# Three-branch token mixer followed by a product-key expert feed-forward layer

A Trainium2 kernel in Tile, and a series of changes to it. Each change is traced through the code, then its result is given.

`trunk` takes 1024 tokens in four parts of 256 through three mixing branches (`sb`, `ns`, `hg`), a gated merge and an expert layer; the parts in `DENSE` run that layer as matmuls over 128 expert blocks, the other two by gathered rows. Projections split each F32 operand into a high and a low F16 half and run three matmuls per 128-row slice into a `ps_mm` bank. Branch work is a list of `items`, each run in four staggered stages, while each `Piece` outside `ending` is emitted either when its `before` falls due, with its `deps` first, or earlier when a DVE or PE load budget allows. The order in which the Python code emits instructions is the program order, from which the framework derives the waits between engines that data dependencies need. Tiles come from tagged pools with a fixed number of slots, and the routing weights of the `DENSE` parts go through `stage` tiles to `d_G` in DRAM.

## The inputs

The reference program's inputs, by name, type and shape:

~~~text
x: float32 [1, 1024, 1024]
norm_mix: float32 [1, 1024]
norm_ffn: float32 [1, 1024]
w_in: float32 [1, 1024, 7960]
nsa_w_cmp_k: float32 [1, 2048, 64]
nsa_w_cmp_v: float32 [1, 2048, 64]
nsa_cmp_pe: float32 [1, 32, 64]
hgrn_norm: float32 [1, 512]
hgrn_lower_bounds: float32 [1, 512]
w_branch_sb: float32 [1, 512, 1024]
w_branch_nsa: float32 [1, 512, 1024]
w_branch_hgrn: float32 [1, 512, 1024]
w_out: float32 [1, 1024, 1024]
peer_w_q: float32 [1, 1024, 1024]
peer_sub_keys: float32 [1, 2, 128, 64]
peer_u: float32 [1, 16384, 1024]
peer_v: float32 [1, 16384, 1024]
norm_final: float32 [1024]
~~~

## The kernel

This version passes the check below. Parts that the changes do not touch are left out, as marked.

~~~python
import math
from contextlib import ExitStack
import numpy as np
import concourse.bass as bass
import concourse.tile as tile
from concourse import mybir
from concourse._compat import with_exitstack
F32 = mybir.dt.float32
F16 = mybir.dt.float16
BF16 = mybir.dt.bfloat16
I32 = mybir.dt.int32
U32 = mybir.dt.uint32
U8 = mybir.dt.uint8
AF = mybir.ActivationFunctionType
ALU = mybir.AluOpType
AX = mybir.AxisListType
PSUM = bass.MemoryType.PSUM
RPE, RDVE, REND, PD = 3.5, 3.0, 5.0, 1.2
PACE0, PACE, PB = 135, 420, 3.0
TP, LEAD = 3, 3
EVERY = 2
RB, WB, AT, ZB, TB = 5, 4, 8, 2, 3
T = 1024
D = 1024
TH = 512
NEGB = -(2.0 ** 100)
LOG_EXP = "natural_log_exp_and_others"
SW, SH, SH2, SM_ = 2.0 ** 9, 2.0 ** 6, 2.0 ** 3, 2.0 ** 3
SO = (2.0 ** 5, 2.0 ** 4, 2.0)
PS = 1.0 / (SW * SH)
EPS = 1e-6
SGT, SA = 2.0 ** 10, 2.0 ** 4
NEXP = 16384
TOPK = 16
SLOPES = [2.0 ** -(h + 1) for h in range(8)]
B_SBQ, B_SBK, B_SBV, B_NQ, B_NKV, B_NG = 0, 4, 8, 12, 16, 22
B_HQ, B_HF, B_HI, B_HG, B_MG, B_WO, B_PQ = 23, 27, 31, 35, 39, 63, 71
NBLK = 79
class Part:
    def __init__(self, i, t0, n):
        self.i, self.t0, self.n = i, t0, n
        self.nt, self.ti0 = n // 128, t0 // 128
        self.first, self.last = t0 == 0, t0 + n == T
PARTS = [Part(i, i * 256, 256) for i in range(4)]
DENSE = PARTS[1:3]
TD = DENSE[0].t0
@with_exitstack
def trunk(ctx: ExitStack, tc: tile.TileContext, a: dict, out: bass.AP):
    nc = tc.nc
    V, S, G, P = nc.vector, nc.scalar, nc.gpsimd, nc.tensor
    cst = ctx.enter_context(tc.tile_pool(name="cst", bufs=1))
    sm = ctx.enter_context(tc.tile_pool(name="sm", bufs=2))
    hpl = ctx.enter_context(tc.tile_pool(name="hpl", bufs=1))
    gat = ctx.enter_context(tc.tile_pool(name="gat", bufs=1))
    drm = ctx.enter_context(tc.tile_pool(name="drm", bufs=1, space=bass.MemoryType.DRAM))
    htp = ctx.enter_context(tc.tile_pool(name="htp", bufs=2))
    wpl = ctx.enter_context(tc.tile_pool(name="wpl", bufs=2))
    w4 = ctx.enter_context(tc.tile_pool(name="w4", bufs=4))
    wk = ctx.enter_context(tc.tile_pool(name="wk", bufs=1))
    ps_mm = ctx.enter_context(tc.tile_pool(name="ps_mm", bufs=2, space=PSUM))
    mix = ExitStack()
    per = mix.enter_context(tc.tile_pool(name="per", bufs=1))
    w2 = mix.enter_context(tc.tile_pool(name="w2", bufs=1))
    ps_z = mix.enter_context(tc.tile_pool(name="ps_z", bufs=ZB, space=PSUM))
    ps_tr = mix.enter_context(tc.tile_pool(name="ps_tr", bufs=TB, space=PSUM))
    ps_ov = mix.enter_context(tc.tile_pool(name="ps_ov", bufs=6 - ZB - TB, space=PSUM))
    mixing = [True]
    def log_exp():
        tc.keep_in_program_order(S.preload_act_table_set(LOG_EXP))
    def load(t, src):
        nc.sync.dma_start(t, src)
        return t
    def W4(name, shape=(128, 1024), dt=F32):
        return w4.tile(list(shape), dt, tag="w4", name=name)
    def W2(name, shape=(128, 512), dt=F32, tag="at", bufs=AT):
        return (wk if tag in ("at", "pre", "sg") else w2).tile(list(shape), dt, tag=tag, name=name, bufs=bufs)
    def PT(shape, name):
        if mixing[0]:
            return ps_tr.tile(list(shape), F32, tag="tr", name=name)
        return ps_mm.tile(list(shape), F32, tag="mm", name=name)
    def PRE(name, pt):
        return W2(name, (128, pt.n), tag="pre", bufs=3)
    def WT(name, pt, c, shape=(128, 1024), dt=F32):
        return wk.tile(list(shape), dt, tag=f"o{c}", name=name, bufs=1) if pt.last else W4(name, shape, dt)
    def SM(name, shape, dt=F32, bufs=None):
        return sm.tile(list(shape), dt, tag="sm" + name.split("_")[0], name=name, bufs=bufs)
# ... lines 87 to 89 left out
    packed = load(cst.tile([128, 273], F32, name="packed"), a["c_packed"])
    ident, rowv, iota16 = packed[:, 0:128], packed[:, 128:129], packed[:, 129:145]
    forced = packed[:, 145:273].rearrange("p (a b) -> p a b", a=8)
    small = load(cst.tile([128, 40], F32, name="small"), a["small"])
    peT, hnorm, hlb = small[:, 0:32], small[:, 32:36], small[:, 36:40]
    identb = cst.tile([128, 128], BF16, name="identb")
    V.tensor_copy(identb, ident)
    ones = cst.tile([128, 128], F32, name="ones")
    G.memset(ones, 1.0)
    zero1 = cst.tile([128, 1], F32, name="zero1")
    G.memset(zero1, 0.0)
    eps1 = cst.tile([128, 1], F32, name="eps1")
    G.memset(eps1, EPS)
    sbmask = cst.tile([128, 128], BF16, name="sbmask")
    G.memset(sbmask, 0.0)
    G.affine_select(out=sbmask, in_=sbmask, compare_op=ALU.is_gt, fill=NEGB, base=-127, pattern=[[1, 128]], channel_multiplier=1)
    cmask = cst.tile([128, 128], BF16, name="cmask")
    G.memset(cmask, 0.0)
    G.affine_select(out=cmask, in_=cmask, compare_op=ALU.is_ge, fill=NEGB, base=0, pattern=[[-1, 128]], channel_multiplier=1)
    nslope = cst.tile([128, 8], F32, name="nslope")
    for h in range(8):
        G.memset(nslope[:, h:h + 1], -SLOPES[h])
    lvmask = cst.tile([128, 7, 64], U8, name="lvmask")
    iota16r = cst.tile([128, 16, 8], F16, name="iota16r")
    iorep = cst.tile([128, 128, 4], F16, name="iorep")
    dwin = cst.tile([128, 384], F32, name="dwin")
    keys = cst.tile([128, 256], F32, name="keys")
# ... lines 117 to 124 left out
    lt = cst.tile([128, 4], F32, name="lt")
    V.tensor_tensor(lt, hlb, hlb, op=ALU.subtract)
    S.activation(lt, lt, AF.Exp)
    lr = cst.tile([128, 4], F32, name="lr")
    V.reciprocal(lr, lt)
    V.tensor_tensor(lt, lt, lr, op=ALU.mult)
    lower = cst.tile([128, 4], F32, name="lower")
    V.tensor_tensor(lower, lt, lt, op=ALU.subtract)
    olower = cst.tile([128, 4], F32, name="olower")
    V.tensor_scalar(olower, lower, -1.0, 1.0, op0=ALU.mult, op1=ALU.add)
    kwin = per.tile([64, 2, 512], F32, name="kwin")
    ksel = per.tile([81, 2, T], F32, name="ksel")
    vsel = per.tile([128, 8, 128], F32, name="vsel")
    vwin = per.tile([128, 4, 128], F32, name="vwin")
    kcT = per.tile([64, 2, 64], F32, name="kcT")
    vcT = per.tile([64, 2, 64], F32, name="vcT")
    V.memset(kcT, 0.0)
    V.memset(vcT, 0.0)
    xhist = per.tile([128, 2, 16], F32, name="xhist")
    hgS = [per.tile([128, 128], F32, name=f"hgS{h}") for h in range(4)]
    for h in range(4):
        V.memset(hgS[h], 0.0)
    def dram(name, shape, dt=F32):
        return drm.tile(list(shape), dt, name=name)
# ... lines 149 to 156 left out
    def split(hi, lo, src, scale):
        S.activation(hi, src, AF.Copy, scale=scale)
        V.scalar_tensor_tensor(lo, in0=src, scalar=scale, in1=hi, op0=ALU.mult, op1=ALU.subtract)
    def rms_scale(src, name, junk, tg=""):
# ... lines 161 to 173 left out
        V.tensor_tensor(u, u, ms, op=ALU.mult)
        V.tensor_scalar(u, u, -0.5, 1.5, op0=ALU.mult, op1=ALU.add)
        V.tensor_tensor(y, y, u, op=ALU.mult)
        return y
    def load_w(blk, name, pt, br=False):
        nk = 4 if br else 8
        w = wpl.tile([128, 2, nk, 128], F16, tag="wp", name=f"w_{name}", bufs=WB)
        key = (br, blk)
        if pt.first:
            raw = gat.tile([128, nk, 128], F32, tag="rows", name=f"wr_{name}", bufs=RB)
            nc.sync.dma_start(raw, (a["wbr"] if br else a["wblk"])[blk])
            split(w[:, 0], w[:, 1], raw, SW)
            d_w[key] = dram(f"dw{int(br)}_{blk}", (128, 2, nk, 128), F16)
            nc.sync.dma_start(d_w[key], w)
        else:
            nc.sync.dma_start(w, d_w[key])
        return w[:, 0], w[:, 1]
    def mm3(ps, w, act, nk):
        wh, wl = w
        ah, al = act
        n = 3 * nk
        i = 0
        for k in range(nk):
            for l, r in ((wh, ah), (wh, al), (wl, ah)):
                P.matmul(ps, l[:, k, :], r[:, k, :], start=(i == 0), stop=(i == n - 1))
                i += 1
    def proj(blk, act, name, pt):
        w = load_w(blk, name, pt)
        ps = ps_mm.tile([128, TH], F32, tag="mm", name=f"pj_{name}")[:, 0:pt.n]
        mm3(ps, w, act, 8)
        return ps
    def transposed(src, name, pre=False):
        n = src.shape[1]
        if pre:
            tr = ps_mm.tile([128, TH], F32, tag="mm", name=f"tr_{name}")
        else:
            tr = PT([128, TH], f"tr_{name}")
        for c in range(0, n, 128):
            P.transpose(tr[:, c:c + 128], src[:, c:c + 128], ident)
        return tr[:, 0:n]
    gbc = {}
    def norm_rows(xt, gname, nm, ht=None):
        ht = W4(f"ht_{nm}") if ht is None else ht
        y = rms_scale(xt, nm, ht)
        V.scalar_tensor_tensor(ht, in0=xt, scalar=y, in1=gbc[gname], op0=ALU.mult, op1=ALU.mult)
        return ht
    def norm_cols(ht, hh, hl, tl, kk, scale, nm):
        trv = transposed(ht[:, kk * 512:(kk + 1) * 512], f"{nm}_{kk}").rearrange("p (k t) -> p k t", k=4)
        split(hh[:, kk * 4:kk * 4 + 4, tl * 128:(tl + 1) * 128], hl[:, kk * 4:kk * 4 + 4, tl * 128:(tl + 1) * 128], trv, scale)
    h2 = hpl.tile([128, 2, 8, TH], F16, tag="h2", name="h2", bufs=1)
    spread = {}
    hTs, outs = {}, {}
    own_h2 = {}
    def h2_cols(pt):
        if pt.last:
            if not own_h2:
                own_h2[0] = htp.tile([128, 2, 8, pt.n], F16, tag="hT", name="h2_last")
            return own_h2[0][:, 0], own_h2[0][:, 1]
        c = (pt.t0 - TD) % TH
        return h2[:, 0, :, c:c + pt.n], h2[:, 1, :, c:c + pt.n]
    def branch_out(pt, br):
        if (pt.i, br) not in outs:
            ob = wk.tile([128, 2, 4, pt.n], F16, tag=f"o{br}", name=f"o{br}_{pt.i}", bufs=1)
            outs[pt.i, br] = (ob[:, 0], ob[:, 1])
        return outs[pt.i, br]
    class Piece:
        def __init__(self, fn, after=-10, before=1 << 30, deps=(), vector=False):
            self.fn, self.after, self.before, self.deps, self.done, self.vector = fn, after, before, list(deps), False, vector
        def ready(self, t):
            return self.after <= t - 4 and all(d.done or d.ready(t) for d in self.deps)
        def emit(self, t):
            if not self.done:
                for d in self.deps:
                    d.emit(t)
# ... lines 248 to 250 left out
    def norm_pieces(pt):
        nm = f"n{pt.i}"
        ht = {}
        def rows(tl):
            if tl == 0:
                t = htp.tile([128, 2, 8, pt.n], F16, tag="hT", name=f"hT{pt.i}")
                hTs[pt.i] = (t[:, 0], t[:, 1])
                gbc["norm_mix"] = load(W4(f"gm{pt.i}"), a["norm_mix"].to_broadcast([128, D]))
            r0 = pt.t0 + tl * 128
            xt = load(W4(f"x_{pt.i}_{tl}"), a["x"][r0:r0 + 128, :])
            ht[tl] = norm_rows(xt, "norm_mix", f"{nm}_{tl}")
        def both():
            t = htp.tile([128, 2, 8, pt.n], F16, tag="hT", name=f"hT{pt.i}")
# ... lines 264 to 268 left out
        if pt.first:
            return [both] + [lambda tl=tl, kk=kk: norm_cols(ht[tl], *hTs[pt.i], tl, kk, SH, f"{nm}_{tl}") for tl in range(pt.nt) for kk in range(2)]
        fns = []
        for tl in range(pt.nt):
            fns.append(lambda tl=tl: rows(tl))
            fns += [lambda tl=tl, kk=kk: norm_cols(ht[tl], *hTs[pt.i], tl, kk, SH, f"{nm}_{tl}") for kk in range(2)]
        return fns
    def sb_pieces(p, pt, st):
        nm = f"sb{p}_{pt.i}"
        o0, o1 = T - pt.t0 - pt.n, T - pt.t0
        def keep(t, d):
            if not pt.first:
                nc.sync.dma_start(t[:, o1:T], d[:, o1:T])
            if not pt.last:
                nc.sync.dma_start(d[:, o0:o1], t[:, o0:o1])
        def pq():
            ps = proj(B_SBQ + p, hTs[pt.i], f"q_{nm}", pt)
            st["q"] = W2(f"q_{nm}", (128, pt.n), tag="sbq", bufs=1)
            S.activation(st["q"], ps, AF.Copy, scale=0.125 * PS)
        def pk():
            ps = proj(B_SBK + p, hTs[pt.i], f"k_{nm}", pt)
            st["k"] = W2(f"k_{nm}", (128, T), tag="sbk", bufs=2)
            S.activation(st["k"][:, o0:o1][:, ::-1], ps, AF.Copy, scale=PS)
            keep(st["k"], d_k[p])
        def pv():
            ps = proj(B_SBV + p, hTs[pt.i], f"v_{nm}", pt)
            st["vT"] = PRE(f"vT_{nm}", pt)
            S.activation(st["vT"][:, ::-1], ps, AF.Copy, scale=PS)
        def pv2():
            tr = transposed(st["vT"], f"v_{nm}", True)
            st["v"] = W2(f"v_{nm}", (128, T), tag="sbv", bufs=1)
            S.activation(st["v"][:, o0:o1], tr, AF.Copy)
            keep(st["v"], d_v[p])
        return [pq, pk, pv, pv2]
    def sb_items(p, pt, st):
        nm = f"sb{p}_{pt.i}"
        res = []
        def chunk(tl, hh, c0, c1, W):
# ... lines 307 to 309 left out
            def logits():
                z = ps_z.tile([128, 512], F32, tag="z", name=f"z_{un}")
# ... lines 312 to 328 left out
            def turned():
                tr = ps_tr.tile([128, TH], F32, tag="tr", name=f"tra_{un}")
                for c in range(0, n, 128):
                    P.transpose(tr[:, c:c + 128], x["r"][:, c:c + 128], ident)
                x["aT"] = W2(f"aT_{un}")
                S.activation(x["aT"][:, 0:n], tr[:, 0:n], AF.Copy)
            def values():
                if tl == 0 and hh == 0 and c0 == 0:
                    st["ov"] = ps_ov.tile([128, 4, 128], F32, tag="ov", name=f"ov_{nm}")
                for c in range(0, n, 128):
                    vb = r0 + c0 + c
                    P.matmul(st["ov"][:, tl, b:b + 64], x["aT"][:, c:c + 128], st["v"][:, vb + b:vb + b + 64], start=(c0 + c == 0), stop=(c0 + c == W - 128))
            return [logits, weights, turned, values]
        for tl in range(pt.nt):
            W = 128 * (pt.ti0 + tl + 1)
# ... lines 344 to 346 left out
        def out():
            st["o"] = W2(f"o_{nm}", (128, pt.n))
            S.activation(st["o"], st["ov"][:, 0:pt.nt].rearrange("p a b -> p (a b)"), AF.Copy)
        def out2():
            oh, ol = branch_out(pt, 0)
            tr = transposed(st["o"], f"o_{nm}")
            split(oh[:, p, :], ol[:, p, :], tr, SO[0])
        res.append([None, None, out, out2])
        return res
    def nsa_kv_pieces(pt, st):
# ... lines 357 to 361 left out
        def shifted(which, dst, name):
            ps = proj(B_NKV + which, hTs[pt.i], f"{name}_{nm}", pt)
            for g in range(2):
                c = t0 % dst.shape[2]
                S.activation(dst[0:64, g, c:c + n], ps[g * 64:(g + 1) * 64, :], AF.Copy, scale=PS)
        def plain(which, name):
            ps = proj(which, hTs[pt.i], f"{name}_{nm}", pt)
            st[name] = PRE(f"{name}_{nm}", pt)
            S.activation(st[name], ps, AF.Copy, scale=PS)
        def token_major(dst, name):
            tr = transposed(st[name], f"{name}_{nm}", True)
            c = pt.ti0 % dst.shape[1]
            S.activation(dst[:, c:c + pt.nt, :].rearrange("p a b -> p (a b)"), tr, AF.Copy)
        def weights(which):
            st["cw", which] = load(W4(f"cw{which}_{nm}", (128, 16, 64)), a["wcmp"][which])
# ... lines 377 to 397 left out
        def compress(which, dst):
            pk = ps_mm.tile([64, 2, np_], F32, tag="mm", name=f"pk{which}_{nm}")
            for j in range(16):
                P.matmul(pk[:, :, 0:ncb], st["cw", which][:, j, :], st["xp", which][:, j, :, 0:ncb], start=(j == 0), stop=(j == 15))
            V.tensor_copy(dst[:, :, c0:c1], pk[:, :, 0:ncb])
        def turn_values():
            st["vc"] = SM(f"vc_{nm}", [64, 2, 64], bufs=1)
            pv = ps_mm.tile([64, 2, 64], F32, tag="mm", name=f"pvc_{nm}")
# ... lines 406 to 408 left out
            st["base"] = load(per.tile([17, n], F32, tag="base", name=f"base_{nm}"), a["c_base"][:, t0:t0 + n])
        def gates():
            tr = transposed(st["ng"], f"ng_{nm}", True)
            st["gts"] = SM(f"gts_{nm}", [128, pt.nt, 24])
            S.activation(st["gts"], tr.rearrange("p (a b) -> p a b", b=128)[:, :, 0:24], AF.Copy)
# ... lines 414 to 420 left out
        def pq(i):
            if i == 0:
                st["qh"] = W2(f"qh_{gn}", (81, 4, pt.n), tag="qh", bufs=1)
            ps = proj(B_NQ + 2 * g + i, hTs[pt.i], f"nq{i}_{gn}", pt)
            for u in range(2):
                S.activation(st["qh"][0:64, 2 * i + u, :], ps[u * 64:u * 64 + 64, :], AF.Copy, scale=0.125 * PS / SLOPES[4 * g + 2 * i + u])
        return [lambda: pq(0), lambda: pq(1)]
    def nsa_items(g, tl, pt, st, kv):
# ... lines 429 to 433 left out
        def oa():
            return st["og"][:, tl, :].rearrange("p (h d) -> p h d", h=4)
        def c_logits():
# ... lines 437 to 439 left out
            zc = ps_z.tile([128, 4, 64], F32, tag="z", name=f"zc_{tn}")
# ... lines 441 to 453 left out
        def c_norm():
            s, zs = x["s"], x["zs"]
            V.reciprocal(zs, zs)
            if ti == 0:
                V.tensor_scalar(zs, zs, rowv, None, op0=ALU.mult)
            V.tensor_tensor(s, s, zs.unsqueeze(2).to_broadcast([128, 4, 64]), op=ALU.mult)
# ... lines 460 to 472 left out
        def c_rows():
            tr = ps_tr.tile([128, 128], F32, tag="tr", name=f"trs_{tn}")
            P.transpose(tr[0:32, :], x["sel"], ident)
            V.tensor_tensor(st["qh"][64:81, :, ts], kv["base"][:, ts].unsqueeze(1).to_broadcast([17, 4, 128]), tr[0:17, :].unsqueeze(1).to_broadcast([17, 4, 128]), op=ALU.add)
        def c_turn():
            trp = ps_tr.tile([64, 4, 128], F32, tag="tr", name=f"trp_{tn}")
            for i in range(4):
                P.transpose(trp[:, i, :], x["s"][:, i, :], ident)
            x["pT"] = W2(f"pT_{tn}", (64, 4, 128))
            S.activation(x["pT"], trp, AF.Copy)
        def c_values():
            ovc = ps_ov.tile([128, 4, 64], F32, tag="ov", name=f"ovc_{tn}")
            for i in range(4):
                P.matmul(ovc[:, i, :], x["pT"][:, i, :], kv["vc"][:, g, :], start=True, stop=True)
            gv = kv["gts"][:, tl, :].rearrange("p (h c) -> p h c", c=3)[:, 4 * g:4 * g + 4, 0:1]
            V.tensor_tensor(oa(), ovc, gv.to_broadcast([128, 4, 64]), op=ALU.mult)
        res = [[c_logits, c_norm, c_turn, c_values], [None, c_select, None, None], None, [None, None, c_rows, None]]
        sums = {}
        def head(br, i):
            lo = max(0, ti - 2) if br == 2 else 0
            W = (ti - lo + 1) * 128
# ... lines 494 to 499 left out
            def logits():
# ... lines 501 to 505 left out
                for c, (c0, c1) in enumerate(cs):
                    z = ps_z.tile([128, 512], F32, tag="z", name=f"z_{bn}_{c0}")
# ... lines 508 to 526 left out
            def weights():
                for c, e in enumerate(y["e"]):
                    S.activation(e, e, AF.Exp, scale=-1.0, bias=y["nmx"][:, 0:1] if nz == 1 else y["nmx"][:, 2:3], accum_out=sums[br][:, i, c:c + 1])
            def turned():
                y["eT"] = []
                for (c0, c1), e in zip(cs, y["e"]):
                    n = c1 - c0
                    tr = ps_tr.tile([128, TH], F32, tag="tr", name=f"tre_{bn}_{c0}")
# ... lines 535 to 539 left out
            def values():
                if i == 0:
                    sums["ob"] = ps_ov.tile([128, 4, 64], F32, tag="ov", name=f"ob_{bn}")
# ... lines 543 to 563 left out
        if tl == pt.nt - 1:
            def out(cc):
                oh, ol = branch_out(pt, 1)
                tr = ps_tr.tile([128, TH], F32, tag="tr", name=f"tro_{gn}_{cc}")
                for t in range(pt.nt):
                    P.transpose(tr[:, t * 128:(t + 1) * 128], st["og"][:, t, cc * 128:(cc + 1) * 128], ident)
                split(oh[:, 2 * g + cc, :], ol[:, 2 * g + cc, :], tr[:, 0:pt.n], SO[1])
            res.append([None, None, None, lambda: (out(0), out(1))])
        return res
    def hg_pieces(h, pt, st):
        nm = f"hg{h}_{pt.i}"
        n = pt.n
        def pi():
            ps = proj(B_HI + h, hTs[pt.i], f"i_{nm}", pt)
            st["iT"] = PRE(f"iT_{nm}", pt)
            S.activation(st["iT"], ps, AF.Copy, scale=PS)
        def pi2():
            tr = transposed(st["iT"], f"i_{nm}", True)
            st["iv"] = W2(f"iv_{nm}", (128, n), tag="iv", bufs=2)
            S.activation(st["iv"], tr, AF.Copy)
        def pg(i, blk):
            if i == 0:
                st["raw"] = W2(f"raw_{nm}", (128, 3, n), tag="raw", bufs=2)
            ps = proj(blk + h, hTs[pt.i], f"r{i}_{nm}", pt)
            S.activation(st["raw"][:, i], ps, AF.Copy, scale=PS)
        return [pi, pi2, lambda: pg(0, B_HF), lambda: pg(1, B_HQ), lambda: pg(2, B_HG)]
    def hg_items(h, pt, st):
# ... lines 591 to 593 left out
        def chunks(t):
            return t.rearrange("p (c t) -> p c t", c=nt)
        def A2(name, tag, dt=F32):
            return W2(f"{name}_{nm}", (128, n), dt, tag, 1)
# ... lines 598 to 615 left out
        def diagonal():
            x["att"] = att = A2("att", "hga")
            k, q = x["k"], st["raw"][:, 1]
            pa = ps_z.tile([128, 512], F32, tag="z", name=f"pd_{nm}")[:, 0:n]
# ... lines 620 to 623 left out
        def level(lv):
# ... lines 625 to 627 left out
            def halves(t):
                return t.rearrange("p (s u w) -> p s u w", u=2, w=w)
            def spans():
                y["X"] = X = W2(f"X{lv}_{nm}", (128, n))
                b4 = halves(x["b"])
                V.tensor_tensor(halves(X), b4, b4[:, :, 0:1, w - 1:w].to_broadcast([128, ns, 2, w]), op=ALU.subtract)
                S.activation(X, X, AF.Abs)
                S.activation(X, X, AF.Exp, scale=-1.0)
            def products():
                raw = st["raw"]
                kq = bass.AP(tensor=raw.tensor, offset=raw.offset, ap=[list(raw.ap[0]), [2 * w, ns], [n + w, 2], [1, w]])
                X4 = halves(y["X"])
                V.tensor_tensor(X4, X4, kq, op=ALU.mult)
            def matmuls():
                X = y["X"]
                y["pa"] = pa = ps_z.tile([128, 512], F32, tag="z", name=f"pa{lv}_{nm}")[:, 0:n // 2]
# ... lines 644 to 646 left out
            def put():
                att = halves(x["att"])[:, :, 1, :].rearrange("p (c s) w -> p c s w", c=nt)
                mask = lvmask[:, lv, :].rearrange("p (s w) -> p s w", w=w).unsqueeze(1).to_broadcast([128, nt, ns // nt, w])
                V.copy_predicated(att, mask, y["pa"].rearrange("p (c s w) -> p c s w", c=nt, w=w))
# ... lines 651 to 665 left out
        def state():
            b, q, iv = x["b"], st["raw"][:, 1], st["iv"]
            x["ov"] = ov = ps_ov.tile([128, TH], F32, tag="ov", name=f"ov_{nm}")[:, 0:n]
            for c in range(nt):
# ... lines 670 to 672 left out
                pS = ps_tr.tile([128, 128], F32, tag="tr", name=f"pS{c}_{nm}")
                P.matmul(pS, x["kt"][:, cs], iv[:, cs], start=True, stop=True)
                V.scalar_tensor_tensor(hgS[h], in0=hgS[h], scalar=b[:, c * 128 + 127:c * 128 + 128], in1=pS, op0=ALU.mult, op1=ALU.add)
        def squares():
            x["sq"] = W2(f"sq_{nm}", (128, n))
            S.activation(x["sq"], x["ov"], AF.Square)
            x["ss"] = ps_tr.tile([128, TH], F32, tag="tr", name=f"ss_{nm}")[:, 0:n]
            P.matmul(x["ss"], ones, x["sq"], start=True, stop=True)
# ... lines 681 to 688 left out
        return [[decays, diagonal, None, None]] + [level(lv) for lv in range(7)] + [[ends, turn_keys, state, None], [None, None, squares, gated]]
    def gate_pieces(r, pt, st):
        def one(i):
            if i == 0:
                st["mg"] = W2(f"mg{r}_{pt.i}", (128, 6, pt.n), tag="mg", bufs=1)
            j, br = divmod(r * 6 + i, 3)
            ps = proj(B_MG + br * 8 + j, hTs[pt.i], f"mg{br}_{j}_{pt.i}", pt)
            S.activation(st["mg"][:, i], ps, AF.Copy, scale=PS)
        return [lambda i=i: one(i) for i in range(6)]
    def sigmoids(hg, mg, ng):
        work = []
        if hg:
            raw = hg[0]["raw"]
            sg = W2(f"sg_{hg[1]}", (128, 2, raw.shape[2]))
            work += [(raw[:, 0], raw[:, 0]), (sg, raw[:, 1:3])]
        if ng:
            work.append((ng["gts"], ng["gts"]))
        if mg:
            work.append((mg[0]["mg"], mg[0]["mg"]))
        with tc.high_priority():
            for o, x in work:
                tc.keep_in_program_order(S.activation(o, x, AF.Sigmoid))
            log_exp()
        if hg:
            V.tensor_tensor(raw[:, 1:3], raw[:, 1:3], sg, op=ALU.mult)
        if mg:
            nc.sync.dma_start(d_g[mg[1].i % 2][:, mg[2] * 6:mg[2] * 6 + 6, :], mg[0]["mg"])
    def tail_pieces(pt):
        st = {}
        n = pt.n
        def merge(j):
            if j == 0:
                t = htp.tile([128, 2, 8, n], F16, tag="hT", name=f"m{pt.i}")
                st["m"] = (t[:, 0], t[:, 1])
            sg = load(W2(f"sg{j}_{pt.i}", (128, 3, n), tag="sg", bufs=2), d_g[pt.i % 2][:, j * 3:j * 3 + 3, :])
            for br in range(3):
                w = load_w(br * 8 + j, f"b{br}_{j}_{pt.i}", pt, br=True)
                pb = ps_mm.tile([128, TH], F32, tag="mm", name=f"pb{br}_{j}_{pt.i}")[:, 0:n]
                mm3(pb, w, outs[pt.i, br], 4)
                V.scalar_tensor_tensor(sg[:, br], in0=pb, scalar=1.0 / (SW * SO[br]), in1=sg[:, br], op0=ALU.mult, op1=ALU.mult)
                if br:
                    V.tensor_tensor(sg[:, 0], sg[:, 0], sg[:, br], op=ALU.add)
            split(st["m"][0][:, j, :], st["m"][1][:, j, :], sg[:, 0], SM_)
        def wo(j):
            if j == 0:
                both = htp.tile([128, pt.nt, D], F32, tag="hT", name=f"x2_{pt.i}") if pt.last else None
                st["x2"] = [load(both[:, tl] if pt.last else W4(f"x2_{pt.i}_{tl}"), a["x"][pt.t0 + tl * 128:pt.t0 + (tl + 1) * 128, :]) for tl in range(pt.nt)]
            ps = proj(B_WO + j, st["m"], f"wo{j}_{pt.i}", pt)
            st["y", j] = PRE(f"y{j}_{pt.i}", pt)
            S.activation(st["y", j], ps, AF.Copy, scale=1.0 / (SW * SM_))
        def wo2(j):
            tr = transposed(st["y", j], f"wo{j}_{pt.i}")
            for tl in range(pt.nt):
                xv = st["x2"][tl][:, j * 128:(j + 1) * 128]
                V.tensor_tensor(xv, xv, tr[:, tl * 128:(tl + 1) * 128], op=ALU.add)
        def norm(tl):
            if tl == 0:
                gbc["norm_ffn"] = load(WT(f"gf{pt.i}", pt, 1), a["norm_ffn"].to_broadcast([128, D]))
            nc.sync.dma_start(d_x2[pt.ti0 + tl], st["x2"][tl])
            st["ht"] = norm_rows(st["x2"][tl], "norm_ffn", f"f{pt.i}_{tl}", WT(f"ht_f{pt.i}_{tl}", pt, tl * 2))
            if pt not in DENSE:
                nc.sync.dma_start(d_h2[pt.ti0 + tl], st["ht"])
        def norm2(tl, kk):
            norm_cols(st["ht"], *h2_cols(pt), tl, kk, SH2, f"f{pt.i}_{tl}")
        merges = [lambda j=j: merge(j) for j in range(8)]
        rest = [lambda: wo(0)]
        for j in range(1, 8):
            rest += [lambda j=j: wo(j), lambda j=j: wo2(j - 1)]
        rest.append(lambda: wo2(7))
        for tl in range(pt.nt):
            rest += [lambda tl=tl: norm(tl)] + [lambda tl=tl, kk=kk: norm2(tl, kk) for kk in range(2)]
        return merges, rest
    def score_pieces(pt, st):
        def pq(h):
            if h == 0:
                both = WT(f"ts{pt.i}", pt, 2, (128, 2, pt.nt, 8, 2, 16))
                st["ts"], st["ti"] = both[:, 0], both[:, 1].bitcast(U32)
            ps = proj(B_PQ + h, h2_cols(pt), f"pq{h}_{pt.i}", pt)
            st["pq", h] = PRE(f"pq{h}_{pt.i}", pt)
            S.activation(st["pq", h], ps, AF.Copy, scale=1.0 / (SW * SH2))
        def pq2(h):
# ... lines 770 to 774 left out
            for z, v, t, i in four:
                V.max(t[:, 0:8], z)
            for z, v, t, i in four:
                V.match_replace(v, t[:, 0:8], z, -3.0e38)
            for z, v, t, i in four:
                V.max_index(i[:, 0:8], t[:, 0:8], z)
            for z, v, t, i in four:
                V.max(t[:, 8:16], v)
            for z, v, t, i in four:
                V.max_index(i[:, 8:16], t[:, 8:16], v)
        fns = [lambda: pq(0)]
        for h in range(1, 8):
            fns += [lambda h=h: pq(h), lambda h=h: pq2(h - 1)]
        return fns + [lambda: pq2(7)]
    def route(pt, tile_no, ts_, ti_, gate):
        nm = f"rt{tile_no}"
# ... lines 791 to 855 left out
    def rows(name):
        return gat.tile([128, D], F32, tag="rows", name=name, bufs=RB)
    taken = [0, None]
    def late_rows(name):
# ... lines 860 to 864 left out
        if j >= 4:
            return wk.tile([128, D], F32, tag=f"o{j - 4}", name=name, bufs=1)
        if j % 2 == 0:
            taken[1] = htp.tile([128, 2, D], F32, tag="hT", name=f"rr_{name}")
# ... lines 869 to 881 left out
    def mark():
        account()
        v, p = load_["DVE"] - total_[0], load_["PE"] - total_[1]
        total_[:] = load_["DVE"], load_["PE"]
        marks.append((next(i for i in reversed(nc.cur_bb.bb.instructions) if i.engine == mybir.EngineType.DVE), v, p))
# ... lines 887 to 889 left out
            def rows(tau):
                return [tau * (p + PB) if k >= PACE0 else 0.0 for k, (_, v, p) in enumerate(marks)]
# ... lines 892 to 904 left out
    def gather_tile(ti):
        row = late_rows if ti // 2 == PARTS[-1].i else rows
        h2 = load(rows(f"gh2_{ti}"), d_h2[ti])
        idx = load(gat.tile([128, 128], I32, tag="gidx", name=f"gidx_{ti}", bufs=1), d_idx[ti])
        gate = load(gat.tile([128, 128], F32, tag="ggate", name=f"ggate_{ti}", bufs=2), d_gate[ti])
        hpre = gat.tile([128, 128], F32, tag="hpre", name=f"hpre_{ti}", bufs=1)
        G.memset(hpre, 0.0)
        act = gat.tile([128, 128], F32, tag="act", name=f"act_{ti}", bufs=1)
# ... lines 913 to 922 left out
        for c in range(128):
            vr = row(f"v{ti}_{c}")
            G.indirect_dma_start(out=vr, out_offset=None, in_=a["peer_v"], in_offset=bass.IndirectOffsetOnAxis(ap=idx[:, c:c + 1], axis=0))
            with paced():
                V.scalar_tensor_tensor(acc, in0=vr, scalar=act[:, c:c + 1], in1=acc, op0=ALU.mult, op1=ALU.add)
        with tc.high_priority():
            log_exp()
# ... lines 930 to 934 left out
    ROUTE_STEPS = 11
    def routes(pt, tl, tsa, tia):
# ... lines 937 to 939 left out
        gate = gate.rearrange("p h k -> p (h k)")
        if pt not in DENSE:
            idx = SM(f"idx_{ti}", [128, 128], I32, bufs=1)
            V.scalar_tensor_tensor(af, in0=af, scalar=128.0, in1=bf, op0=ALU.mult, op1=ALU.add)
            V.tensor_copy(idx, af)
            nc.sync.dma_start(d_idx[ti], idx)
# ... lines 946 to 948 left out
    def keep_route(ti):
        tr = ps_tr.tile([128, 3, 128], F32, tag="tr", name=f"trr_{ti}")
# ... lines 951 to 953 left out
        if i not in spread:
            spread[i] = per.tile([128, 4, PARTS[i].n], F16, tag="spread", name=f"spread{i}")
# ... lines 956 to 960 left out
    NI = 128
    stepped = [0]
    def spread_pieces(pt):
        stage = {}
        def four(q):
            n0 = pt.t0 - TD + q * 4
            if q % 4 == 0:
                stage[0] = per.tile([128, 128, 16], F32, tag="stage", name=f"stage{n0}")
            sp = spread[pt.i][:, :, q * 4:q * 4 + 4]
            hs = W4(f"hot{n0}", (128, 4, 128, 4), F16)
            V.tensor_tensor(hs[:, 0:2], iorep.unsqueeze(1).to_broadcast([128, 2, 128, 4]), sp[:, 0:2].unsqueeze(2).to_broadcast([128, 2, 128, 4]), op=ALU.is_equal)
            V.tensor_tensor(hs[:, 2:4], hs[:, 1:2].to_broadcast([128, 2, 128, 4]), sp[:, 2:4].unsqueeze(2).to_broadcast([128, 2, 128, 4]), op=ALU.mult)
            ps = ps_mm.tile([128, 4, 128], F32, tag="mm", name=f"gb{n0}")
            for n in range(4):
                P.matmul(ps[:, n, :], hs[:, 0, :, n], hs[:, 2, :, n], start=True, stop=False)
                P.matmul(ps[:, n, :], hs[:, 0, :, n], hs[:, 3, :, n], start=False, stop=True)
            m0 = q % 4 * 4
            S.activation(stage[0][:, :, m0:m0 + 4].rearrange("p i n -> p n i"), ps, AF.Copy, scale=SA / SGT)
            if q % 4 == 3:
                nc.sync.dma_start(d_G[n0 // 16], stage[0])
        return [lambda q=q: four(q) for q in range(pt.n // 4)]
    items, start, end = [], {}, {}
    state = {}
    def put(key, its):
        start[key] = len(items)
        items.extend(its)
        end[key] = len(items) - 1
    for pt in PARTS:
        state[pt.i, "kv"] = {}
        for r in range(4):
            g, tl = divmod(r, 2)
            state[pt.i, r, "hg"], state[pt.i, r, "sb"] = {}, {}
            state[pt.i, r, "ns"] = state[pt.i, r - 1, "ns"] if tl else {}
            put((pt.i, r, "hg"), hg_items(r, pt, state[pt.i, r, "hg"]))
            put((pt.i, r, "ns"), nsa_items(g, tl, pt, state[pt.i, r, "ns"], state[pt.i, "kv"]))
            put((pt.i, r, "sb"), sb_items(r, pt, state[pt.i, r, "sb"]))
    pieces = []
    ending = []
    def chain(fns, after=-100, before=1 << 30, deps=(), vector=False, to=None):
        res = []
        for fn in fns:
            p = Piece(fn, after, before, list(deps) + res[-1:], vector)
            res.append(p)
        (pieces if to is None else to).extend(res)
        return res
    def at(pt, r, kind, table, other=-10):
        i = pt.i * 4 + r
        return table.get((i // 4, i % 4, kind), other)
    N = len(items)
    norms, gates, rests, routed = {}, {}, {}, {}
    for pt in PARTS:
        i = pt.i
        norms[i] = chain(norm_pieces(pt), at(pt, -2, "hg", start), at(pt, -1, "hg", start, 0), rests[i - 2][-1:] if i > 1 else ())
        here = norms[i][-1:]
        kv = chain(nsa_kv_pieces(pt, state[i, "kv"]), at(pt, -1, "ns", end), start[i, 0, "ns"], here)
        for r in range(4):
            hg, ns, sb = (state[i, r, k] for k in ("hg", "ns", "sb"))
            if r in (0, 2):
                chain(nsa_q_pieces(r // 2, pt, ns), at(pt, r - 1, "ns", end), start[i, r, "ns"], here)
            sbp = sb_pieces(r, pt, sb)
            chain(sbp[1:2], at(pt, r - 2, "sb", end), start[i, r, "sb"], here)
            chain(sbp[0:1] + sbp[2:], at(pt, r - 1, "sb", end), start[i, r, "sb"], here)
            p = chain(hg_pieces(r, pt, hg), at(pt, r - 2, "hg", end), start[i, r, "hg"], here)
            mg = None
            if r:
                mg = ({}, pt, r - 1)
                p = p + chain(gate_pieces(r - 1, pt, mg[0]), at(pt, r - 1, "hg", start), start[i, r, "hg"], here)
            elif i:
                prev = PARTS[i - 1]
                mg = (gates[i - 1], prev, 3)
                p = p + gates["p", i - 1]
            ng = state[i, "kv"] if r == 0 else None
            if ng is not None:
                p = p + kv[1:2]
            sig = chain([lambda hg=hg, mg=mg, ng=ng, nm=f"{r}_{i}": sigmoids((hg, nm), mg, ng)], -10, start[i, r, "hg"], p)
            if r == 0 and i:
                gates["s", i - 1] = sig
        gates[i] = {}
        gates["p", i] = chain(gate_pieces(3, pt, gates[i]), at(pt, 3, "hg", start), N if pt.last else start[i + 1, 0, "hg"], here)
        if pt.last:
            gates["s", i] = chain([lambda mg=(gates[i], pt, 3): sigmoids(None, mg, None)], -10, N, gates["p", i])
        merges, rest = tail_pieces(pt)
        rests[i] = []
        state[i, "tail"] = (merges, rest)
    laid = []
    def place_tail(pt):
        i = pt.i
        merges, rest = state[i, "tail"]
        nxt = i + 1
        DL = ((0, 'sb'), (1, 'ns'), (2, 'hg'), (2, 'sb')) if i else ((0, 'ns'), (0, 'sb'), (1, 'hg'), (1, 'ns'))
        dl = lambda j: 1 << 30 if pt.last else start[(nxt,) + DL[j]]
        to = ending if pt.last else None
        m = chain(merges, N - 1 if pt.last else start[nxt, 0, "hg"] - 1, dl(0), gates["s", i], to=to)
        rr = chain(rest, -10, dl(1), m[-1:], to=to)
        rests[i].extend(rr)
        st = {}
        sc = chain(score_pieces(pt, st), -10, dl(2), rr[-1:], to=to)
        def step(tl):
            if ("rt", tl) not in st:
                st["rt", tl] = routes(pt, tl, st["ts"], st["ti"])
            next(st["rt", tl], None)
        rt = chain([lambda tl=tl: step(tl) for tl in range(pt.nt) for _ in range(ROUTE_STEPS)], -10, dl(3), sc[-1:], True, to=to)
        routed[i] = rt[-1]
        if pt in DENSE:
            kept = chain([lambda tl=tl: keep_route(pt.ti0 + tl) for tl in range(pt.nt)], -10, dl(3), rt[-1:] + laid, True)
            laid[:] = chain(spread_pieces(pt), -10, 1 << 30, kept[-1:], True)[-1:]
    for pt in PARTS:
        place_tail(pt)
    for pt in PARTS[2:]:
        norms[pt.i][0].deps += [rests[pt.i - 2][-1], routed[pt.i - 2]]
    log_exp()
    seen_left = [-1]
    todo = sorted(pieces, key=lambda p: p.before)
    due = {"PE": 0.0, "DVE": 0.0}
    last_dve = [0.0]
    t = 0
    while t < N + 3 or todo:
        for p in todo:
            if p.before > t:
                break
            p.emit(t)
        todo = [p for p in todo if not p.done]
        if t == 0:
            later_constants()
        for s_, k in ((c, t - c) for c in (0, 1, 3, 2)):
            if 0 <= k < N and items[k][s_]:
                items[k][s_]()
        account()
        stepped[0] = t
        for e, rate in (("DVE", RDVE), ("PE", RPE if t < N else REND)):
            if e == "PE":
                dv = load_["DVE"] - last_dve[0]
                last_dve[0] = load_["DVE"]
                rate = min(max(rate, PD * dv), 2 * rate)
            due[e] = min(max(due[e] + rate, load_[e] - 3 * rate), load_[e] + 2 * rate)
            n = 0
            if e == "PE" and t >= N + 3:
                left = sum(p.vector for p in todo if not p.done)
                if left % EVERY == 0 and ending and left > EVERY and left != seen_left[0]:
                    ending.pop(0).emit(1 << 20)
                    account()
                seen_left[0] = left
            while load_[e] < due[e]:
                p = next((p for p in todo if not p.done and p.vector == (e == "DVE") and all(d.done for d in p.deps) and p.ready(t + 1)), None) if t < N or not n else None
                if p is None:
                    break
                n += 1
                p.emit(t + 1)
                account()
        todo = [p for p in todo if not p.done]
        mark()
        t += 1
    mixing[0] = False
    def gemm1(i):
        ge = W2(f"ge{i}")
        ps = ps_mm.tile([128, TH], F32, tag="mm", name=f"g1_{i}")
        raw = load(W4(f"uraw{i}", (128, 8, 128)), a["peer_uT"][i])
        u = wpl.tile([128, 2, 8, 128], F16, tag="wp", name=f"us{i}", bufs=WB)
        split(u[:, 0], u[:, 1], raw, SW)
        mm3(ps, (u[:, 0], u[:, 1]), (h2[:, 0], h2[:, 1]), 8)
        S.activation(ge, ps, AF.Gelu, scale=1.0 / (SW * SH2))
        return ge
    order = list(range(NI))
    ges = {}
    for k in range(LEAD):
        ges[order[k]] = gemm1(order[k])
    mix.close()
    late = ctx.enter_context(tc.tile_pool(name="late", bufs=1))
    ps_a = ctx.enter_context(tc.tile_pool(name="ps_a", bufs=1, space=PSUM))
    accs = [ps_a.tile([128, 512], F32, name=f"acc{i}") for i in range(6)]
    acc7 = late.tile([128, 2, 512], F32, name="acc7")
# ... lines 1132 to 1137 left out
    for k, i in enumerate(order):
        if k + LEAD < NI:
            ges[order[k + LEAD]] = gemm1(order[k + LEAD])
        raw = load(late.tile([128, D], F32, tag="vraw", name=f"vraw{i}", bufs=2), a["peer_v"][i * 128:(i + 1) * 128, :])
        v = late.tile([128, 2, D], F16, tag="v", name=f"vs{i}", bufs=6)
        split(v[:, 0], v[:, 1], raw, SW)
        if i // 8 not in gts:
            gts[i // 8] = []
            for c in (0, 16):
                gt = late.tile([128, 16, 8, 16], F32, tag="gt", name=f"gt{i}_{c}", bufs=3)
                nc.sync.dma_start(gt, d_G[c:c + 16, :, i // 8 * 8:i // 8 * 8 + 8, :].rearrange("c p i n -> p c i n"))
                gts[i // 8].append(gt)
        ge = ges.pop(i)
        for c, gt in enumerate(gts[i // 8]):
            gv = ge[:, c * 256:c * 256 + 256].rearrange("p (c n) -> p c n", n=16)
            V.tensor_tensor(gv, gv, gt[:, :, i % 8, :], op=ALU.mult)
        ac = late.tile([128, 2, TH], F16, tag="ac", name=f"ac{i}", bufs=5)
        split(ac[:, 0], ac[:, 1], ge, 1.0)
        group.append((ac, v))
        def gemm2(ps, t, dh, ac, v, start, stop):
            for n, (x, y) in enumerate(((0, 0), (0, 1), (1, 0))):
                P.matmul(ps, ac[:, x, t * 128:(t + 1) * 128], v[:, y, dh * 512:(dh + 1) * 512], start=start and n == 0, stop=stop and n == 2)
        for u in range(6):
            if u in (2, 4) and len(group) == 4:
                d0 = u // 2 - 1
                ps = ps_mm.tile([128, TH], F32, tag="mm", name=f"g2_{i}_{u}")
# ... lines 1164 to 1171 left out
        if k + LEAD >= NI:
            ys.append(load(W4(f"yd{len(ys)}"), d_x2[DENSE[0].ti0 + len(ys)]))
            if k == NI - 1:
                ys.append(load(W4("yd3"), d_x2[DENSE[0].ti0 + 3]))
                gfd = load(late.tile([128, D], F32, tag="v", name="gfd", bufs=6), a["norm_final"].to_broadcast([128, D]))
# ... lines 1177 to 1180 left out
    for t in range(4):
# ... lines 1182 to 1185 left out
        r = rms_scale(y, f"find{t}", late.tile([128, D], F32, tag="vraw", name=f"sqd{t}", bufs=2))
# ... lines 1187 to 1260 left out
def kernel(**inputs):
# ... lines 1262 to 1265 left out
    for name, v in {**_layout(inputs), **_constants()}.items():
        arrays[f"in_{name}_dram"] = v
        args[name] = nc.dram_tensor(f"in_{name}_dram", v.shape, mybir.dt.from_np(v.dtype), kind="ExternalInput").ap()
    out = nc.dram_tensor("out_0_dram", (T, D), F32, kind="ExternalOutput").ap()
# ... lines 1270 to 1274 left out
~~~

## The check

Each version is built for the chip and then run in the instruction-level simulator with its race detector on. The run must end, and the outputs must be finite and agree with the reference within bounds. A version can fail by a data race (a PSUM bank conflict among them), a semaphore race, a deadlock, NaN or inf, wrong values, a read of memory that it has not written, or a refusal by the build. The simulator fills memory that was never written with NaN and refuses most reads of bytes that still belong to an earlier tile. Tile gives a tile its slot at its first write; tiles of one tag take their slots in the order in which the code first writes them, while other ready work may be reordered; a deadlock over slots is found when the kernel is built.

## Change 1, to the kernel above

~~~diff
--- before.py
+++ after.py
@@ -220,7 +220,8 @@
     def norm_cols(ht, hh, hl, tl, kk, scale, nm):
         trv = transposed(ht[:, kk * 512:(kk + 1) * 512], f"{nm}_{kk}").rearrange("p (k t) -> p k t", k=4)
         split(hh[:, kk * 4:kk * 4 + 4, tl * 128:(tl + 1) * 128], hl[:, kk * 4:kk * 4 + 4, tl * 128:(tl + 1) * 128], trv, scale)
-    h2 = hpl.tile([128, 2, 8, TH], F16, tag="h2", name="h2", bufs=1)
+    h2 = hpl.tile([128, 2, 2, 8, PARTS[0].n], F16, tag="h2", name="h2", bufs=1)
+    spare = h2[:, 1].bitcast(F32).rearrange("p a k t -> p (a k t)").rearrange("p (i n) -> p i n", n=16)
     spread = {}
     hTs, outs = {}, {}
     own_h2 = {}
@@ -229,8 +230,8 @@
             if not own_h2:
                 own_h2[0] = htp.tile([128, 2, 8, pt.n], F16, tag="hT", name="h2_last")
             return own_h2[0][:, 0], own_h2[0][:, 1]
-        c = (pt.t0 - TD) % TH
-        return h2[:, 0, :, c:c + pt.n], h2[:, 1, :, c:c + pt.n]
+        j = (pt.i - DENSE[0].i) % 2
+        return h2[:, j, 0], h2[:, j, 1]
     def branch_out(pt, br):
         if (pt.i, br) not in outs:
             ob = wk.tile([128, 2, 4, pt.n], F16, tag=f"o{br}", name=f"o{br}_{pt.i}", bufs=1)
@@ -713,11 +714,14 @@
             V.tensor_tensor(raw[:, 1:3], raw[:, 1:3], sg, op=ALU.mult)
         if mg:
             nc.sync.dma_start(d_g[mg[1].i % 2][:, mg[2] * 6:mg[2] * 6 + 6, :], mg[0]["mg"])
+    closing = []
     def tail_pieces(pt):
         st = {}
         n = pt.n
         def merge(j):
             if j == 0:
+                if pt.last:
+                    closing.append(j)
                 t = htp.tile([128, 2, 8, n], F16, tag="hT", name=f"m{pt.i}")
                 st["m"] = (t[:, 0], t[:, 1])
             sg = load(W2(f"sg{j}_{pt.i}", (128, 3, n), tag="sg", bufs=2), d_g[pt.i % 2][:, j * 3:j * 3 + 3, :])
@@ -1117,7 +1121,8 @@
         raw = load(W4(f"uraw{i}", (128, 8, 128)), a["peer_uT"][i])
         u = wpl.tile([128, 2, 8, 128], F16, tag="wp", name=f"us{i}", bufs=WB)
         split(u[:, 0], u[:, 1], raw, SW)
-        mm3(ps, (u[:, 0], u[:, 1]), (h2[:, 0], h2[:, 1]), 8)
+        hh, hl = (h2[:, :, x].rearrange("p j k t -> p k j t") for x in range(2))
+        mm3(ps.rearrange("p (j t) -> p j t", j=2), (u[:, 0], u[:, 1]), (hh, hl), 8)
         S.activation(ge, ps, AF.Gelu, scale=1.0 / (SW * SH2))
         return ge
     order = list(range(NI))
~~~

The change stores `h2` as two per-part halves, has `h2_cols` pick a half and `gemm1` read both through rearranged views, and adds a `spare` view and a `closing` list that nothing yet reads. Two things are to be checked: whether the operand and `ps` views in `gemm1` keep one token order, and whether `spare` is a legal view of the bytes of `h2[:, 1]`.

`h2` holds 2 x 2 x 8 x 256 F16 elements, 16 KiB per partition, as its [2, 8, 512] form did. `h2_cols` gives `j` = 0 to part 1 and `j` = 1 to parts 0 and 2, the same sharing as columns 0 and 256 gave. In `gemm1`, `rearrange("p j k t -> p k j t")` makes `r[:, k, :]` a [128, 2, 256] operand, and `ps.rearrange("p (j t) -> p j t", j=2)` puts element (j, t) in column j * 256 + t. `n0 = pt.t0 - TD + q * 4` numbers the tokens of `d_G` the same way, so `ge` and `gt` meet in one order. The 512 fp32 columns fill one 2 KiB bank.

`h2[:, 1]` is 4096 contiguous F16 elements that start 8192 bytes into the tile. `bitcast(F32)` leaves 2 x 8 x 128 = 2048 words, which flatten and split into [128, 16]. The start is a multiple of 4, as the Trainium skill's page "SBUF — State Buffer" requires. `stage[0] = per.tile(` still takes its own tile and `closing.append(j)` touches only a Python list, so half 1 holds `h2` data alone.

Verdict: it passes the check.

Result: the version passed the check.

## Change 2, on top of change 1

~~~diff
--- before.py
+++ after.py
@@ -720,8 +720,6 @@
         n = pt.n
         def merge(j):
             if j == 0:
-                if pt.last:
-                    closing.append(j)
                 t = htp.tile([128, 2, 8, n], F16, tag="hT", name=f"m{pt.i}")
                 st["m"] = (t[:, 0], t[:, 1])
             sg = load(W2(f"sg{j}_{pt.i}", (128, 3, n), tag="sg", bufs=2), d_g[pt.i % 2][:, j * 3:j * 3 + 3, :])
@@ -969,7 +967,12 @@
         def four(q):
             n0 = pt.t0 - TD + q * 4
             if q % 4 == 0:
-                stage[0] = per.tile([128, 128, 16], F32, tag="stage", name=f"stage{n0}")
+                odd = q % 8 == 4 and not closing
+                if odd and pt is DENSE[0]:
+                    stage[0] = spare
+                else:
+                    pool, tag = (htp, "hT") if odd else (per, "stage")
+                    stage[0] = pool.tile([128, 128, 16], F32, tag=tag, name=f"stage{n0}")
             sp = spread[pt.i][:, :, q * 4:q * 4 + 4]
             hs = W4(f"hot{n0}", (128, 4, 128, 4), F16)
             V.tensor_tensor(hs[:, 0:2], iorep.unsqueeze(1).to_broadcast([128, 2, 128, 4]), sp[:, 0:2].unsqueeze(2).to_broadcast([128, 2, 128, 4]), op=ALU.is_equal)
~~~

The change sends alternate `stage` groups in `four` to `spare` or to an `hT` tile, and removes the append to `closing`. Two things are to be checked: whether writes to `spare` for `DENSE[0]` never overwrite `h2` columns of `DENSE[1]` that `norm2` has stored, and whether `hT` stages interleaved with `m3`, `x2_3` and `h2_last` leave each tile a slot.

`spare` is half 1 of `h2`. Spread pieces of `DENSE[0]` may run until `start[3, 2, "sb"]`, through `laid`, while `norm2` of `DENSE[1]` fills that half by `start[3, 1, "ns"]`; no `deps` entry joins them. A later `four` can therefore put F32 words over stored columns. That fault needs a run, and slots are settled in the build, so the second place is met first.

`htp` has `bufs=2`. `merge(0)` of the last part takes `m3`, which `wo(0)` to `wo(7)` read; `wo(0)` takes `x2_3`, held through `norm`. From `t >= N + 3` one `ending` piece is popped per two vector pieces. `wo(7)` is 13 `ending` pieces, up to 26 vector pieces, after `wo(0)`, and a `q % 8 == 4` group opens every 8. With `closing` always empty, such a group of `DENSE[1]` that opens between them wants a third `hT` slot.

Its activation cannot write, so the `gb` tiles of `q` and `q + 1`, both emptied into that stage, keep both `mm` slots. Later `wo` pieces need `mm`; `m3` is freed only by `wo(7)`; the stage waits for `m3` or for `x2_3`, freed later still. The circle is closed.

Verdict: it deadlocks.

Result: the version deadlocked.

~~~text
DeadlockException: Deadlock detected!
Tile gss_fin7_37824 (needed by I-37825, InstMemset from kernel.py::164) is waiting for a slot of tag 'smgss' of pool 'sm' (bufs=2); all of that tag's slots are held by gss_fin1_35291, gss_fin6_36558.
Tile ss_find0_32613 (needed by I-32614, InstMemset from kernel.py::164) is waiting for a slot of tag 'smss' of pool 'sm' (bufs=2); all of that tag's slots are held by ss_f3_0_23487, ss_f3_1_23579.
Tile hpre_7_36581 (needed by I-36582, InstMemset from kernel.py::913) is waiting for a slot of tag 'hpre' of pool 'gat' (bufs=1); all of that tag's slots are held by hpre_6_35314.
Tile stage464_22716 (needed by I-22729, InstActivation from kernel.py::985) is waiting for a slot of tag 'hT' of pool 'htp' (bufs=2); all of that tag's slots are held by m3_21979, x2_3_22628.
[cut]
~~~

## Change 3, to the kernel above

~~~diff
--- before.py
+++ after.py
@@ -1020,11 +1020,12 @@
             sbp = sb_pieces(r, pt, sb)
             chain(sbp[1:2], at(pt, r - 2, "sb", end), start[i, r, "sb"], here)
             chain(sbp[0:1] + sbp[2:], at(pt, r - 1, "sb", end), start[i, r, "sb"], here)
-            p = chain(hg_pieces(r, pt, hg), at(pt, r - 2, "hg", end), start[i, r, "hg"], here)
+            ripe = lambda d: max(d, start[i, 2, "hg"] + 4) if r == 3 and i > 1 else d
+            p = chain(hg_pieces(r, pt, hg), ripe(at(pt, r - 2, "hg", end)), start[i, r, "hg"], here)
             mg = None
             if r:
                 mg = ({}, pt, r - 1)
-                p = p + chain(gate_pieces(r - 1, pt, mg[0]), at(pt, r - 1, "hg", start), start[i, r, "hg"], here)
+                p = p + chain(gate_pieces(r - 1, pt, mg[0]), ripe(at(pt, r - 1, "hg", start)), start[i, r, "hg"], here)
             elif i:
                 prev = PARTS[i - 1]
                 mg = (gates[i - 1], prev, 3)
@@ -1047,7 +1048,7 @@
         i = pt.i
         merges, rest = state[i, "tail"]
         nxt = i + 1
-        DL = ((0, 'sb'), (1, 'ns'), (2, 'hg'), (2, 'sb')) if i else ((0, 'ns'), (0, 'sb'), (1, 'hg'), (1, 'ns'))
+        DL = ((0, 'sb'), (1, 'ns'), (2, 'hg'), (3, 'hg')) if i else ((0, 'ns'), (0, 'sb'), (1, 'hg'), (1, 'ns'))
         dl = lambda j: 1 << 30 if pt.last else start[(nxt,) + DL[j]]
         to = ending if pt.last else None
         m = chain(merges, N - 1 if pt.last else start[nxt, 0, "hg"] - 1, dl(0), gates["s", i], to=to)
~~~

The change moves the routing deadline of the middle parts to the next part's `(3, 'hg')` start and raises the `after` of the `r == 3` `hg_pieces` and `gate_pieces` in later parts. Two things are to be checked: whether the longer-lived `ts` tile leaves `w4` slots for tiles first written meanwhile, and whether the delayed pieces are still emitted before the `sigmoids` and `hg_items` that read them.

`WT(f"ts{pt.i}", pt, 2, ...)` gives parts 1 and 2 one `w4` tile of 1024 words, one slot of 4, now read until `start[i + 1, 3, "hg"]`. While part 1's tile lives, part 3's `norm_pieces`, which take `x_`, `gm` and `ht_` from `w4`, carry `routed[pt.i - 2]` in `deps`; their deadline is `start[2, 3, "hg"]` too, and `emit` runs `deps` first. The `hot` tiles of part 1 follow `rt[-1:]` through `kept`, and part 2's tail waits for `start[3, 0, "hg"] - 1`. The `cw` tiles belong to `nsa_kv_pieces`, due at the part's `(0, "ns")` start, so they stand in `todo` ahead of the preceding part's merges, due at `(0, 'sb')`. While part 2's tile lives, `hot` tiles have three slots, each freed by its eight matmuls, and part 3's tail uses `o{c}` and `hT` tiles.

`ripe` raises only `after`, which `ready` reads. `before` stays `start[i, 3, "hg"]` for both chains and for `sigmoids`, which has them as `deps`. Each step first emits every piece with `before` <= t, `deps` first, and only then calls `items[k][s_]()`. Head 2 has 10 `hg` items, so `start[i, 2, "hg"] + 4` lies before that deadline. Head 3's `raw` takes head 1's slot of two, and `mg` was stored by the earlier `sigmoids`.

Verdict: it passes the check.

Result: the version passed the check.

## Change 4, on top of change 1

~~~diff
--- before.py
+++ after.py
@@ -220,8 +220,9 @@
     def norm_cols(ht, hh, hl, tl, kk, scale, nm):
         trv = transposed(ht[:, kk * 512:(kk + 1) * 512], f"{nm}_{kk}").rearrange("p (k t) -> p k t", k=4)
         split(hh[:, kk * 4:kk * 4 + 4, tl * 128:(tl + 1) * 128], hl[:, kk * 4:kk * 4 + 4, tl * 128:(tl + 1) * 128], trv, scale)
-    h2 = hpl.tile([128, 2, 2, 8, PARTS[0].n], F16, tag="h2", name="h2", bufs=1)
-    spare = h2[:, 1].bitcast(F32).rearrange("p a k t -> p (a k t)").rearrange("p (i n) -> p i n", n=16)
+    both = hpl.tile([128, 2, 128, 16], F32, tag="h2", name="h2", bufs=1)
+    h2 = both.bitcast(F16).rearrange("p j i n -> p (j i n)").rearrange("p (j x k t) -> p j x k t", j=2, x=2, k=8)
+    spare = both[:, 1]
     spread = {}
     hTs, outs = {}, {}
     own_h2 = {}
@@ -715,13 +716,12 @@
         if mg:
             nc.sync.dma_start(d_g[mg[1].i % 2][:, mg[2] * 6:mg[2] * 6 + 6, :], mg[0]["mg"])
     closing = []
+    taken_h2 = set()
     def tail_pieces(pt):
         st = {}
         n = pt.n
         def merge(j):
             if j == 0:
-                if pt.last:
-                    closing.append(j)
                 t = htp.tile([128, 2, 8, n], F16, tag="hT", name=f"m{pt.i}")
                 st["m"] = (t[:, 0], t[:, 1])
             sg = load(W2(f"sg{j}_{pt.i}", (128, 3, n), tag="sg", bufs=2), d_g[pt.i % 2][:, j * 3:j * 3 + 3, :])
@@ -753,6 +753,8 @@
             if pt not in DENSE:
                 nc.sync.dma_start(d_h2[pt.ti0 + tl], st["ht"])
         def norm2(tl, kk):
+            if pt is DENSE[1]:
+                taken_h2.add(DENSE[0])
             norm_cols(st["ht"], *h2_cols(pt), tl, kk, SH2, f"f{pt.i}_{tl}")
         merges = [lambda j=j: merge(j) for j in range(8)]
         rest = [lambda: wo(0)]
@@ -969,7 +971,12 @@
         def four(q):
             n0 = pt.t0 - TD + q * 4
             if q % 4 == 0:
-                stage[0] = per.tile([128, 128, 16], F32, tag="stage", name=f"stage{n0}")
+                odd = q % 8 == 4 and not closing and pt not in taken_h2
+                if odd and pt is DENSE[0]:
+                    stage[0] = spare
+                else:
+                    pool, tag = (htp, "hT") if odd else (per, "stage")
+                    stage[0] = pool.tile([128, 128, 16], F32, tag=tag, name=f"stage{n0}")
             sp = spread[pt.i][:, :, q * 4:q * 4 + 4]
             hs = W4(f"hot{n0}", (128, 4, 128, 4), F16)
             V.tensor_tensor(hs[:, 0:2], iorep.unsqueeze(1).to_broadcast([128, 2, 128, 4]), sp[:, 0:2].unsqueeze(2).to_broadcast([128, 2, 128, 4]), op=ALU.is_equal)
~~~

The change allocates `h2` as F32 tile `both`, sends alternate `stage` groups to `spare` or an `hT` tile under a `taken_h2` test, and removes the append to `closing`. Two things are to be checked: whether `hT` stages emitted among the last part's `ending` pieces leave every `hT` tile a slot, and whether no `spare` group is still in use when `norm2` writes that half for `DENSE[1]`.

`taken_h2` only ever receives `DENSE[0]`, and with the append gone `closing` stays empty, so for `DENSE[1]` `odd` is just `q % 8 == 4`. Tag `hT` has two slots. In the last part's `ending` list come eight `merge` pieces, whose first takes `m3`, then `wo(0)`, which takes `x2_3`. One such piece is popped per two vector pieces, so up to 26 vector pieces lie between `wo(0)` and `wo(7)`, and an odd group opens every 8.

That group's stage is a third `hT` tile. Its activation waits for a slot, so `gb` of `q` stays full, and `gb` of `q + 1`, bound for the same stage, fills the second `mm` slot. No pop falls between those two, since `left` is odd there. Each remaining `wo` needs an `mm` slot; `m3` is freed by `wo(7)` and `x2_3` by the later `norm`. Stage waits for `m3`, `m3` for `wo`, `wo` for `mm`, `mm` for the stage.

The `spare` place is faulty too: the test stands at `q % 4 == 0`, so an open group can go on writing after `norm2` of `DENSE[1]`. That shows only in a run; the slot circle stops the build first.

Verdict: it deadlocks.

Result: the version deadlocked.

~~~text
DeadlockException: Deadlock detected!
Tile gss_fin7_37825 (needed by I-37826, InstMemset from kernel.py::164) is waiting for a slot of tag 'smgss' of pool 'sm' (bufs=2); all of that tag's slots are held by gss_fin1_35292, gss_fin6_36559.
Tile ss_find0_32614 (needed by I-32615, InstMemset from kernel.py::164) is waiting for a slot of tag 'smss' of pool 'sm' (bufs=2); all of that tag's slots are held by ss_f3_0_23488, ss_f3_1_23580.
Tile hpre_7_36582 (needed by I-36583, InstMemset from kernel.py::917) is waiting for a slot of tag 'hpre' of pool 'gat' (bufs=1); all of that tag's slots are held by hpre_6_35315.
Tile stage464_22717 (needed by I-22730, InstActivation from kernel.py::989) is waiting for a slot of tag 'hT' of pool 'htp' (bufs=2); all of that tag's slots are held by m3_21980, x2_3_22629.
[cut]
~~~
